# A change to a kernel

A Trainium2 kernel in raw Bass. Each change is traced through the code before it is run; then its result is given, and at the end why.

## The inputs

From the reference program:

~~~python
D_MODEL = 2048
BATCH = 1
SEQ = 512
DEPTH = 1
DEC_BATCH = 8
DEC_SEQ = 1
PAST_LEN = 4096
PAGE_SIZE = 128
EPS = 1e-6
NEG_INF = -1e30
MIX_WIDTH = D_MODEL
A_GROUPS = 4
A_DIM = 128
A_WIDTH = A_GROUPS * A_DIM
CHUNK = 128
B_HEADS = 16
B_KV_HEADS = 2
B_HEAD_DIM = 64
GQA = B_HEADS // B_KV_HEADS
B_WIDTH = B_HEADS * B_HEAD_DIM
B_KV_WIDTH = B_KV_HEADS * B_HEAD_DIM
WINDOW = 128
N_BUCKETS = 32
MAX_DISTANCE = 128
C_HEADS = 4
C_QK_DIM = 64
C_V_DIM = 128
C_QK_WIDTH = C_HEADS * C_QK_DIM
C_WIDTH = C_HEADS * C_V_DIM
MLSTM_CHUNK = 64
IN_SPLITS = (A_WIDTH, A_WIDTH, B_WIDTH, B_KV_WIDTH, B_KV_WIDTH,
             C_QK_WIDTH, C_QK_WIDTH, C_WIDTH, C_WIDTH, C_HEADS, C_HEADS)
IN_WIDTH = sum(IN_SPLITS)
IN_OFFSETS = tuple(int(o) for o in np.cumsum(IN_SPLITS)[:-1])
D_FF = 5632
CONV_W = 3
kernel_name = "hybrid_sgu_swa_mlstm_convffn_step"
~~~

The reference program's inputs, by name, type and shape:

~~~text
x_prompt: float32 [1, 512, 2048]
x_sample: float32 [8, 1, 2048]
cache_swa_k: float32 [1, 8, 128, 2, 64]
cache_swa_v: float32 [1, 8, 128, 2, 64]
state_mlstm_C: float32 [1, 8, 4, 64, 128]
state_mlstm_n: float32 [1, 8, 4, 64]
state_mlstm_m: float32 [1, 8, 4]
state_ffn_conv: float32 [1, 8, 2, 11264]
rel_bias: float32 [32, 16]
norm1: float32 [1, 2048]
w_in: float32 [1, 2048, 3848]
a_v_gain: float32 [1, 512]
a_spatial_w: float32 [1, 4, 128, 128]
a_spatial_b: float32 [1, 4, 128]
b_q_gain: float32 [1, 64]
b_k_gain: float32 [1, 64]
b_sinks: float32 [1, 16]
c_gate_bias: float32 [1, 8]
c_h_gain: float32 [1, 512]
w_out: float32 [1, 2048, 2048]
norm2: float32 [1, 2048]
w_up: float32 [1, 2048, 11264]
ffn_conv_w: float32 [1, 3, 11264]
ffn_conv_b: float32 [1, 11264]
w_down: float32 [1, 5632, 2048]
~~~

## The kernel

This version passes the check below. Parts that the changes do not touch are left out, as marked.

~~~python
from contextlib import ExitStack
import numpy as np
import concourse.bass as bass
from concourse import mybir
F32 = mybir.dt.float32
F32R = mybir.dt.float32r
ACT = mybir.ActivationFunctionType
ALU = mybir.AluOpType
AX_X = mybir.AxisListType.X
P = 128
D = 2048
KC = D // P
# ... lines 13 to 28 left out
COL_C, COL_AV, COL_BK, COL_BQ, COL_AU, COL_G = 2304, 512, 2048, 1024, 0, 3840
# ... lines 30 to 42 left out
def bucket_table():
# ... lines 44 to 48 left out
def hybrid_layer(nc, io):
# ... lines 50 to 70 left out
    ident = keep.take("ident", [P, P])
# ... lines 72 to 74 left out
    vrow = keep.take("vrow", [48, P])
    vecs = keep.take("vecs", [P, 48])
# ... lines 77 to 84 left out
    gbi = keep.take("gbi", [4, 1])
    gbf = keep.take("gbf", [36, 1])
# ... lines 87 to 96 left out
    wg_raw = z0.take("wg_raw", [P, KC, S])
    rel33 = z0.take("rel33", [33, 16])
    hot = z0.take("hot", [33, 384])
    brow = z0.take("brow", [16, 384])
# ... lines 101 to 107 left out
    ps = ctx.enter_context(nc.psum_tensor("ps", [P, 8, 512], F32))
# ... lines 109 to 113 left out
    out_done = sem("out_done")
# ... lines 115 to 125 left out
    x_in = [sem(f"x_in{i}") for i in range(5)]
    vec_in, misc_in, wg_in = sem("vec_in"), sem("misc_in"), sem("wg_in")
# ... lines 128 to 130 left out
    vec_tr, vec_ev, rs_diag, rs_mm, rs_ready = (sem(n) for n in ("vec_tr", "vec_ev", "rs_diag", "rs_mm", "rs_ready"))
# ... lines 132 to 143 left out
    w_in, w_out, w_up, w_down = io["w_in"], io["w_out"], io["w_up"], io["w_down"]
# ... lines 145 to 175 left out
    ns = z1.take("ns", [P, 2 * S])
    nq = z1.take("nq", [P, 2, S])
    hs = z1.take("hs", [P, 3, 32])
    m0 = z1.take("m0", [4, S])
# ... lines 180 to 231 left out
    def s(name):
        if name not in sems:
            sems[name] = sem(name)
        return sems[name]
# ... lines 236 to 252 left out
    def store(eng, dst, src):
        out_count[0] += 16
        eng.dma_start(dst, src).then_inc(out_done, 16)
# ... lines 256 to 276 left out
    def norms_pe(pe, g):
        for k in NORM_SLICES[g]:
            pe.wait_ge(s("norm_sq"), k + 1)
            mm = nc.tensor.matmul(ps[:, 6 + k % 2, :], pairones[:], nsq[:, k % 2, :], start=True, stop=True)
        return mm
    def norms_dve(dve, g, link):
        for k in NORM_SLICES.get(g, ()):
            if k >= 2:
                dve.wait_ge(s("norm_out"), k - 1)
            nc.vector.tensor_scalar(nvar[:, k % 2, :], ps[:, 6 + k % 2, :], 1.0 / 64, EPS,
                                    ALU.mult, ALU.add).then_inc(s("norm_var"), 1)
        for k in NORM_SLICES.get(g, ()):
            tile, gain = b_tile(k)
            dve.wait_ge(s("norm_root"), k + 1)
            link(nc.vector.reciprocal(nvar[:, k % 2, :], nvar[:, k % 2, :]))
            nc.vector.scalar_tensor_tensor(out=zT[:, tile, 0:T], in0=zT[:, tile, 0:T], scalar=vecs[:, gain:gain + 1],
                                           in1=nvar[:, k % 2, :], op0=ALU.mult, op1=ALU.mult)\
                .then_inc(s("norm_out"), 1)
            dve.wait_ge(s("norm_out"), k + 1)
    @block.tensor
    def _(pe):
        def unit_mm(q0, bank, before=None):
            for k in range(4):
                pe.wait_ge(w_lo, q0 + (k + 1))
                if before is not None:
                    before(k)
                tile_mm(k, bank, whi, wlo)
        def tile_mm(k, bank, w_h, w_l, x_h=None, x_l=None):
            x_h, x_l = x_h or act_hi, x_l or act_lo
            for kind, (w, x) in enumerate(((w_h, x_h), (w_h, x_l), (w_l, x_h))):
                for c in range(4):
                    for h in range(2):
                        mm = nc.tensor.matmul(ps[:, bank + h, 0:NH], w[:, k, c, :],
                                              x[:, 4 * c + k, h * NH:(h + 1) * NH],
                                              start=(k == 0 and kind == 0 and c == 0),
# ... lines 312 to 322 stand in the diff
                pe.wait_ge(x_in[i], 16)
            if idx >= 6:
                pe.wait_ge(x_ev_v if idx % 2 else x_ev_a, (idx - 6) // 2 + 1)
            for c in range(4):
                t = nc.tensor.transpose(ps[:, idx % 6, c * P:(c + 1) * P], xtok[:, i, (4 * cg_ + c) * P:(4 * cg_ + c + 1) * P],
# ... lines 328 to 346 stand in the diff
        unit_mm(4, 2)
        with pe.Fori(1, (SLICE0 + 1) // 2) as i:
            for u in range(2):
                pe.wait_ge(z_free, i * 2 + (u + 1))
                unit_mm(i * 8 + 4 * u, 2 * u)
        def keys_and_values(g):
            for i in range(2):
                h = 2 * (g - SLICE0) + i
                for j in range(NB):
                    nc.tensor.transpose(ps[:, 4 + i, j * P:(j + 1) * P], zT[:, Z_CV + h, j * P:(j + 1) * P], ident[:])
            for j in range(NB):
                t = nc.tensor.transpose(ps[:, 6, j * P:(j + 1) * P], zT[:, Z_CK + g - SLICE0, j * P:(j + 1) * P], ident[:])
            if g > SLICE0:
                for h in range(4):
                    t = nc.tensor.transpose(ps[0:S, 7, h * P:(h + 1) * P], zT[:, Z_CV + h, T:N], ident[:])
                return t
            pe.wait_ge(s("c_rows"), 1)
            for j in range(NB):
                nc.tensor.transpose(ps[:, 7, 4 * j:4 * j + 4], gi[:, 2, j * P:(j + 1) * P], ident[0:4, 0:4])
                nc.tensor.transpose(ps[:, 7, 16 + 4 * j:20 + 4 * j], gi[:, 5, j * P:(j + 1) * P], ident[0:4, 0:4])
            for hp in range(2):
                for q in range(2):
                    nc.tensor.matmul(ps[64 * q:64 * q + 64, 7, 64 + 16 * hp:80 + 16 * hp], sel[:, 2 * hp + q, 0:64],
                                     gs[:].rearrange("p a b -> p (a b)"), start=True, stop=True)
            for h in range(4):
                t = nc.tensor.matmul(ps[:, 7, 128 + S * h:128 + S * (h + 1)], sel[:, h, :], gi[:, 7, T:N],
                                     start=True, stop=True)
            return t
        def scores(h):
            r, t2 = 64 * (h % 2), h // 2
            nc.tensor.matmul(ps[:, 4, :], sel[:, h, :], gi[:, 6, 0:T], start=True, stop=True)
            for j in range(NB):
                b, at = SCORE_AT[j]
                mm = nc.tensor.matmul(ps[:, b, at:at + T - j * P], zT[r:r + 64, Z_CK + t2, j * P:(j + 1) * P],
                                      zT[r:r + 64, Z_CQ + t2, j * P:T], start=True, stop=True)
            return mm
        def outputs(h):
# ... lines 384 to 388 left out
            if h == 0:
                for hp in range(2):
                    mm = nc.tensor.transpose(ps[0:S, 7, hp * P:(hp + 1) * P], kws[:, hp, :], ident[:])
# ... lines 392 to 414 left out
        def late(g):
            if g == 21:
# ... lines 417 to 422 left out
                for c in range(4):
                    mm = nc.tensor.transpose(ps[:, 6, c * P:(c + 1) * P], ws[:, c, :], ident[:])
# ... lines 425 to 431 left out
            if g in (27, 28):
                for i in range(2):
                    for j in range(NB):
                        nc.tensor.transpose(ps[:, 4 + i, j * P:(j + 1) * P],
                                            zT[:, Z_AV + 2 * (g - 27) + i, j * P:(j + 1) * P], ident[:])
# ... lines 437 to 467 left out
        for j in range(NB):
            t = nc.tensor.transpose(ps[:, 0, j * P:(j + 1) * P], zT[:, Z_BV, j * P:(j + 1) * P], ident[:])
        t.then_inc(s("b_t"), 1)
        nc.tensor.transpose(ps[:, 1, 0:P], zT[:, Z_BK, T - P:T], ident[:])
        nc.tensor.transpose(ps[0:S, 1, 128:256], zT[:, Z_BK, T:N], ident[:])
        nc.tensor.transpose(ps[0:S, 1, 256:384], zT[:, Z_BV, T:N], ident[:]).then_inc(s("b_t"), 1)
        for c in range(4):
            t = nc.tensor.transpose(ps[0:S, 5, c * P:(c + 1) * P], zT[:, Z_AV + c, T:N], ident[:])
        t.then_inc(s("a_v8"), 1)
        pe.wait_ge(s("kc_in"), 16 * 4)
        for b in range(S):
            t = nc.tensor.transpose(ps[:, 2 + b // 4, (b % 4) * P:(b % 4 + 1) * P], kc_[:, b, :], ident[:])
# ... lines 480 to 486 left out
        nc.tensor.transpose(ps[:, 3, 0:P], s_t[:], ident[:]).then_inc(s("b_s8t"), 1)
        pe.wait_ge(s("b_p8"), 1)
        nc.tensor.transpose(ps[:, 2, 0:P], s_s[:, 0:P], ident[:]).then_inc(s("b_p8t"), 1)
# ... lines 490 to 495 left out
        for kv in range(2):
            with pe.Fori(0, 2) as it:
# ... lines 498 to 509 left out
                def turn(n):
# ... lines 511 to 513 left out
                    for r in range(2):
                        for kb in range(0 if i else 1, 2):
                            t = nc.tensor.transpose(ps[:, 6, (2 * r + kb) * P:(2 * r + kb + 1) * P],
                                                    sx[:, n % 4, r, kb * P:(kb + 1) * P], ident[:])
# ... lines 518 to 546 left out
        def up_mm(q0, bank, before=None):
# ... lines 548 to 571 left out
        def turn_params(grp, d0):
# ... lines 573 to 576 left out
            for c in range(2 * GC):
                t = nc.tensor.transpose(ps[:, 6, 20 * c:20 * c + 20], par_rows[:, c // GC, (c % GC) * P:(c % GC + 1) * P],
                                        ident[0:20, 0:20])
            t.then_inc(s("par_turn"), 1)
        def up_units(q0, use0, j, before=None, params=None):
# ... lines 582 to 601 left out
        def turn_tail(r):
# ... lines 603 to 605 left out
            for c in range(4):
                t = nc.tensor.transpose(ps[0:S + 2, b, c * P:(c + 1) * P], ztail[:, 4 * r + c, :], ident[:])
            t.then_inc(s("t_turn"), 1)
        def turn_y(dt):
            pe.wait_ge(s("d_add"), (NG - 1) * 16 + dt + 3)
            if dt >= 2:
                pe.wait_ge(s("y_read"), dt - 1)
            for j in range(NB):
                t = nc.tensor.transpose(ps[:, dt % 2, j * P:(j + 1) * P], xT[:, dt, j * P:(j + 1) * P], ident[:])
            t.then_inc(s("y_turn"), 1)
        pe.wait_ge(z_free, U_FFN + 8 * NG + 2)
        tails = iter(range(FC // 2))
        for _ in range(6):
            turn_tail(next(tails))
        pe.wait_ge(s("g_lo"), NG * GC)
        for m in range(GC):
            for k in down_mm(4 * (U_ALL - GC + m), (NG - 1) * 16 + 4 * m):
                if 4 * m + k >= 1:
                    turn_y(4 * m + k - 1)
                    turn_tail(next(tails))
        turn_y(15)
        turn_tail(next(tails))
        assert next(tails, None) is None
        pe.wait_ge(s("t_read"), FC // 2)
        for q in range(4):
            if q == 0:
                pe.wait_ge(s("d_add"), NG * 16 + 2)
            for c in range(4):
                t = nc.tensor.transpose(ps[0:S, 4 + q, c * P:(c + 1) * P], xT[:, 4 * q + c, T:N], ident[:])
        t.then_inc(s("y8_turn"), 1)
    @block.scalar
    def _(act):
        link = Chain(act, chain_a)
        def q_hi(q, k, slot, landed):
            if k == 0:
                act.wait_ge(raw_in[slot], landed)
            act.wait_ge(w_used, q + 1)
            nc.scalar.activation(whi[:, k, :, :], rawq(k, slot), ACT.Copy)\
                .then_inc(w_hi, 1)
# ... lines 645 to 669 stand in the diff
            nc.scalar.activation(xT[:, 4 * c4:4 * c4 + 4, i * P:(i + 1) * P],
                                 ps[:, idx % 6, :].rearrange("p (c n) -> p c n", c=4), ACT.Copy).then_inc(x_ev_a, 1)
        act.wait_ge(x_ev_a, 8)
        act.wait_ge(x_ev_v, 9)
        act.wait_ge(vec_ev, 1)
        act.wait_ge(wg_in, 16)
        act.wait_ge(ring_zero, 2)
        gates = wg_raw[:].rearrange("p (c k) n -> p k c n", k=4)
        nc.scalar.activation(whi[:, :, :, 0:4], gates[:, :, :, 0:4], ACT.Copy)
        nc.scalar.activation(whi[:, :, :, 32:36], gates[:, :, :, 4:8], ACT.Copy).then_inc(wg_hi, 1)
        for c in K_ORDER:
            nc.scalar.activation(act_hi[:, c, :], xT[:, c, :], ACT.Copy, scale=vecs[:, G1 + c:G1 + c + 1]).then_inc(h_hi, 1)
        def hi_pairs(first, last):
            with act.Fori(first, last) as i:
                unit_hi(i * 8 + 4, 1, i * 16 + 16)
                unit_hi(i * 8 + 8, 0, i * 16 + 32)
# ... lines 686 to 691 stand in the diff
        act.dma_start(ws[:], io["a_spatial_w"].rearrange("l g t s -> t (l g) s")).then_inc(s("ws_in"), 16)
        asb, asw = io["a_spatial_b"], io["a_spatial_w"]
        act.dma_start(w00[:], bass.AP(tensor=asw.tensor, offset=asw.offset, ap=[[0, P], [P * P, 4], [1, 1]])).then_inc(s("a_in"), 16)
        hi_pairs(0, 2)
        act.wait_ge(s("c_fabs"), 1)
        link(nc.scalar.activation(gf[32:36, 2, :], gf[32:36, 1, :], ACT.Exp, scale=-1.0))
        nc.scalar.activation(gf[32:36, 2, :], gf[32:36, 2, :], ACT.Ln, bias=1.0).then_inc(s("c_ln"), 1)
        hi_pairs(2, 4)
        act.wait_ge(s("c_lines"), 1)
        nc.scalar.activation(gi[:, 7, :], gi[:, 4, :], ACT.Exp, scale=-1.0)
        nc.scalar.activation(gi[:, 5, 0:T], gi[:, 2, 0:T], ACT.Exp, bias=gi[:, 6, T - 1:T])
        nc.scalar.activation(gs[:].rearrange("p a b -> p (a b)"), gs[:].rearrange("p a b -> p (a b)"), ACT.Exp)\
            .then_inc(s("c_exp"), 1)
        store(act, io["m_prompt"].rearrange("l b h -> h (l b)"), gi[:, 4, T - 1:T])
        store(act, io["m_sample"].rearrange("l b h -> h (l b)"), gi[:, 4, T:N])
        hi_pairs(4, (SLICE0 + 1) // 2)
        def values(g):
            for i in range(2):
                nc.scalar.activation(vtok[:, :, 2 * (g - SLICE0) + i, 0:P], ps[:, 4 + i, :].rearrange("p (j n) -> p j n", j=NB),
                                     ACT.Copy).then_inc(s("c_v_read"), 1)
                yield
            if g > SLICE0:
                nc.scalar.activation(v8[:], ps[0:S, 7, :], ACT.Copy).then_inc(s("c_v_read"), 1)
        def decays(h):
            act.wait_ge(s("c_masked"), h + 1)
            for j in range(NB):
                b_j = ct[:, j, h:h + 1]
                last = nc.scalar.activation(dmat[:, DIAG[j]:DIAG[j] + P], tmpm[:, j * P:(j + 1) * P], ACT.Exp, bias=b_j)
                if j < NB - 1:
                    last = nc.scalar.activation(dmat[:, DIAG[j] + P:DIAG[j] + T - j * P], ps[:, 4, (j + 1) * P:T],
                                                ACT.Exp, bias=b_j)
            last.then_inc(s("c_decay"), 1)
            yield
        def outputs(h):
            nc.scalar.activation(qab[:], ps[:, 6, :], ACT.Abs).then_inc(s("c_abs"), 1)
            yield
            if h == 1:
                act.wait_ge(s("c_mem_read"), 1)
                for q in range(2):
                    store(act, io["C_prompt"].rearrange("l b (k two) d e -> two d (l b k) e", two=2)[q],
                          cout[64 * q:64 * q + 64, :, 0:P])
                    store(act, io["n_prompt"].rearrange("l b (k two) d -> two d (l b k)", two=2)[q],
                          cout[64 * q:64 * q + 64, :, P])
        def after_heads():
# ... lines 736 to 739 left out
            for q in range(2):
                act.dma_start(cst[64 * q:64 * q + 64, :, :],
                              io["state_mlstm_C"].rearrange("l b (k two) d e -> two d (l b k) e", two=2)[q])\
# ... lines 743 to 746 left out
        def late(g):
            if g == 21:
                nc.scalar.activation(wst[:].rearrange("p g n -> p (g n)"), ps[:, 6, :], ACT.Copy).then_inc(s("a_wt_read"), 1)
# ... lines 750 to 752 left out
            if g == 22:
                act.dma_start(kc_[1:P, :, :], io["cache_swa_k"][0, :, 1:P].rearrange("b w h d -> w b (h d)")).then_inc(s("kc_in"), 16)
                nc.scalar.activation(zT[:, Z_CO:Z_CO + 4, :], zT[:, Z_CO:Z_CO + 4, :], ACT.Sigmoid).then_inc(s("c_sig"), 1)
                yield
            if g == 24:
                act.dma_start(vc_[1:P, :, :], io["cache_swa_v"][0, :, 1:P].rearrange("b w h d -> w b (h d)")).then_inc(s("kc_in"), 16)
            if g == 26:
# ... lines 760 to 762 left out
                for q in range(2):
                    store(act, io["n_sample"].rearrange("l b (k two) d -> two d (l b k)", two=2)[q], ns[64 * q:64 * q + 64, :])
                    store(act, io["C_sample"].rearrange("l b (k two) d e -> two d (l b k) e", two=2)[q],
                          cst[64 * q:64 * q + 64, :, :])
                act.dma_start(bbc[:], bass.AP(tensor=asb.tensor, offset=asb.offset, ap=[[0, P], [P, 4], [1, P]])).then_inc(s("a_in"), 16)
            if g in (27, 28):
                for i in range(2):
                    v = nc.scalar.activation(vnt[:, :, 2 * (g - 27) + i, :], ps[:, 4 + i, :].rearrange("p (j n) -> p j n", j=NB), ACT.Copy)
# ... lines 771 to 810 left out
        sinks = io["b_sinks"]
# ... lines 812 to 816 left out
        link(nc.scalar.activation(vn8[:], ps[0:S, 5, :], ACT.Copy))
        store(act, io["chunk_v"].rearrange("l b t w -> (l b t) w"), vn8[:])
        act.wait_ge(s("b_t"), 1)
        link(nc.scalar.activation(vtb[:], ps[:, 0, :].rearrange("p (j n) -> p j n", j=NB), ACT.Copy))
        act.wait_ge(s("b_t"), 2)
        link(nc.scalar.activation(ktb[:], ps[:, 1, 0:P], ACT.Copy))
        link(nc.scalar.activation(kv8[:], ps[0:S, 1, 128:384].rearrange("p (a n) -> p a n", a=2), ACT.Copy))
# ... lines 824 to 826 left out
        store(act, io["k_prompt"].rearrange("l b w h d -> (l b w) (h d)"), ktb[:])
        store(act, io["v_prompt"].rearrange("l b w h d -> (l b w) (h d)"), vtb[:, NB - 1, :])
        store(act, io["k_sample"].rearrange("l b w h d -> (l b w) (h d)"), kv8[:, 0, :])
        store(act, io["v_sample"].rearrange("l b w h d -> (l b w) (h d)"), kv8[:, 1, :])
        for i in range(2):
            act.wait_ge(s("b_kct"), 1)
            nc.scalar.activation(kct[:, 4 * i:4 * i + 4, :], ps[:, 2 + i, :].rearrange("p (j n) -> p j n", j=NB),
                                 ACT.Copy).then_inc(s("b_kct_read"), 1)
        act.wait_ge(s("b_s8"), 1)
        nc.scalar.activation(s_t[:], ps[:, 2, 0:P], ACT.Copy).then_inc(s("b_s8_read"), 1)
# ... lines 837 to 839 left out
        nc.scalar.activation(p_t[:], ps[:, 2, 0:P], ACT.Copy).then_inc(s("b_p8t_read"), 1)
        act.wait_ge(s("b_o8_read"), 1)
        for kv in range(2):
            with act.Fori(0, 2) as it:
# ... lines 844 to 851 left out
                def read_turn(n):
# ... lines 853 to 855 left out
                    nc.scalar.activation(pt[:, n % 2, :].rearrange("p (r k) -> p r k", r=2)[:, :, lo:256],
                                         ps[:, 6, :].rearrange("p (r k) -> p r k", r=2)[:, :, lo:256], ACT.Copy)\
# ... lines 858 to 864 left out
        act.wait_ge(out_done, out_count[0])
        act.wait_ge(s("b_ended"), 2)
        barrier(act, 2)
        for c in K_ORDER:
            nc.scalar.activation(act_hi[:, c, :], zT[:, MIX_TILES[c], :], ACT.Copy).then_inc(mix_hi, 1)
        def residual(n, u, tile):
            act.wait_ge(z_free, n + (Z_N + 3))
            nc.scalar.activation(ssq[:, u, :], xT[:, tile, :].rearrange("p a n -> p (a n)"), ACT.Square).then_inc(s("o_sq"), 1)
            nc.scalar.activation(h2_hi[:, tile, :].rearrange("p a n -> p (a n)"), xT[:, tile, :].rearrange("p a n -> p (a n)"),
                                 ACT.Copy, scale=gain2[:, u:u + 1]).then_inc(s("h2_hi"), 1)
# ... lines 875 to 881 left out
        def start_g(n, j):
            act.wait_ge(s("f_zg"), n + 1)
            if j == 0:
                act.wait_ge(s("par_turn"), n_group + 1)
                nc.scalar.activation(cpar[:].rearrange("p a c n -> p (a c n)"), ps[:, 6, 0:40 * GC], ACT.Copy)\
                    .then_inc(s("par_ready"), 1)
                act.wait_ge(s("par_ready"), n_group + 1)
            nc.scalar.activation(cg[:], zg[:, 2:], ACT.Identity, scale=cpar[:, 0, j, 18:19], bias=cpar[:, 0, j, 19:20])\
                .then_inc(s("f_tg"), 1)
        def start_a(n, j):
            act.wait_ge(s("f_za"), n + 1)
            nc.scalar.activation(ca[:], za[:, 2:], ACT.Identity, scale=cpar[:, 1, j, 18:19], bias=cpar[:, 1, j, 19:20])\
# ... lines 894 to 897 left out
        def gated_hi(n, j):
            act.wait_ge(s("f_m"), n + 1)
            nc.scalar.activation(g_hi[:, j, :], gm[:], ACT.Copy).then_inc(s("g_hi"), 1)
# ... lines 901 to 920 left out
        n_group = 0
        ffn_group_act(4 * U_FFN + 4, 8 * U_FFN + 16, 0, 0, False)
        with act.Fori(1, NG) as i:
            ffn_group_act(i * 48 + 4 * (U_FFN + U_GRP - 12 + 1), i * 96 + 8 * (U_FFN + U_GRP - 12 + 2), i * GC, i, True)
        def read_tail(r):
            act.wait_ge(s("t_turn"), r + 1)
            nc.scalar.activation(trow[:, 512 * r:512 * r + 512], ps[0:S + 2, 2 + r % 2, :], ACT.Copy).then_inc(s("t_read"), 1)
        r = 0
        for u in range(U_ALL - GC, U_ALL):
            for k in range(4):
                if u > U_ALL - GC:
                    q_hi(4 * u + k, k, u % 2, 16 * (u // 2 + 1))
                    reads = 1
                else:
                    reads = 2
                for _ in range(reads):
                    if r < 6 or u > U_ALL - GC:
                        if r < FC // 2:
                            read_tail(r)
                            r += 1
        while r < FC // 2:
            read_tail(r)
            r += 1
        act.wait_ge(s("y8_turn"), 1)
        nc.scalar.activation(ytok8[:], ps[0:S, 4:8, :].rearrange("p a n -> p (a n)"), ACT.Copy).then_inc(s("y8_read"), 1)
    def read_y(dve, dt):
        dve.wait_ge(s("y_turn"), dt + 1)
        nc.vector.tensor_copy(ytok[:, :, dt * P:(dt + 1) * P], ps[:, dt % 2, :].rearrange("p (j n) -> p j n", j=NB))\
            .then_inc(s("y_read"), 1)
    @block.vector
    def _(dve):
        link = Chain(dve, chain_v)
        mult, add, sub, mx = ALU.mult, ALU.add, ALU.subtract, ALU.max
        tt, stt, ts = nc.vector.tensor_tensor, nc.vector.scalar_tensor_tensor, nc.vector.tensor_scalar
# ... lines 955 to 962 stand in the diff
            nc.vector.tensor_copy(xT[:, 4 * c4:4 * c4 + 4, i * P:(i + 1) * P],
# ... lines 964 to 969 stand in the diff
        for i, c in enumerate(K_ORDER):
            dve.wait_ge(h_hi, i + 1)
            stt(out=act_lo[:, c, :], in0=xT[:, c, :], scalar=vecs[:, G1 + c:G1 + c + 1], in1=act_hi[:, c, :].bitcast(F32),
                op0=mult, op1=sub).then_inc(h_lo, 1)
        for i in range(NB + 1):
            n = P if i < NB else S
            link(nc.vector.tensor_tensor_reduce(out=xjunk[0:n, :], in0=xtok[0:n, i, :], in1=xtok[0:n, i, :], scale=1.0,
                                                scalar=0.0, op0=mult, op1=add, accum_out=small[0:n, i:i + 1]))
        nc.vector.tensor_scalar(small[:, 8:13], small[:, 0:5], 1.0 / D, EPS, mult, add).then_inc(var_v, 1)
        dve.wait_ge(var_a, 1)
        link(nc.vector.reciprocal(small[:, 24:29], small[:, 16:21]))
        dve.wait_ge(const_made, 1)
        for i in range(NB):
            ts(xjunk[:, i * P:(i + 1) * P], ident[:], small[:, 24 + i:25 + i], None, mult)
        ts(xjunk[0:S, 512:512 + S], ident[0:S, 0:S], small[0:S, 28:29], None, mult).then_inc(rs_diag, 1)
        dve.wait_ge(rs_mm, 1)
        nc.vector.tensor_copy(rs1[:, 0:T], ps[:, 7, :])
        nc.vector.tensor_copy(rs1[:, T:N], ps[:, 6, 256:256 + S]).then_inc(rs_ready, 1)
        dve.wait_ge(rs_ready, 1)
        def read_pairs(first, last):
            with dve.Fori(first, last) as i:
                for u in range(2):
                    dve.wait_ge(w_used, i * 8 + (4 * u + 8))
                    tt(zT[:, bass.ds(i * 2 + u, 1), :].rearrange("p a (h n) -> p (a h) n", h=2), pair(2 * u),
                       halves(rs1[:]), mult).then_inc(z_free, 1)
        read_pairs(0, 2)
        dve.wait_ge(spilled, 16)
        dve.wait_ge(h_lo, KC)
        dve.wait_ge(misc_in, 48)
        r4, rf = slice(0, 4), slice(32, 36)
        tt(halves(gf[rf, 0, :]), ps[rf, 4:6, 0:NH], halves(rs1[rf, :]), mult)
        tt(halves(gi[:, 0, :]), ps[r4, 4:6, 0:NH], halves(rs1[r4, :]), mult).then_inc(s("c_gates_read"), 1)
        dve.wait_ge(s("c_gates_read"), 1)
        link(ts(gf[rf, 0, :], gf[rf, 0, :], gbf[rf, :], None, add))
        stt(out=gf[rf, 1, :], in0=gf[rf, 0, :], scalar=-1.0, in1=gf[rf, 0, :], op0=mult, op1=mx).then_inc(s("c_fabs"), 1)
        link(ts(gi[:, 0, :], gi[:, 0, :], gbi[:], None, add))
        link(ts(gf[rf, 3, :], gf[rf, 0, :], 0.0, None, ALU.min))
        read_pairs(2, 4)
        dve.wait_ge(s("c_ln"), 1)
        link(tt(gf[rf, 3, :], gf[rf, 3, :], gf[rf, 2, :], sub))
        link(nc.vector.memset(gf[rf, 0, :], 1.0))
        link(nc.vector.tensor_tensor_scan(gf[rf, 1, 0:T], gf[rf, 0, 0:T], gf[rf, 3, 0:T], 0.0, mult, add))
        link(nc.vector.tensor_copy(gf[rf, 1, T:N], gf[rf, 3, T:N]))
        link(nc.vector.tensor_copy(gi[:, 1, :], gf[rf, 1, :]))
        link(tt(gi[:, 2, :], gi[:, 0, :], gi[:, 1, :], sub))
        link(nc.vector.tensor_tensor_scan(gi[:, 3, 0:T], gi[:, 2, 0:T], gi[:, 2, 0:T], 0.0, mx, mx))
        link(tt(gi[:, 3, T:N], gi[:, 2, T:N], m0[:], mx))
        link(tt(gi[:, 4, :], gi[:, 1, :], gi[:, 3, :], add))
        link(tt(gs[:, 0, :], gi[:, 2, T:N], gi[:, 3, T:N], sub))
        link(tt(gs[:, 1, :], m0[:], gi[:, 3, T:N], sub))
        ts(gi[:, 6, :], gi[:, 3, :], -1.0, None, mult).then_inc(s("c_lines"), 1)
        dve.wait_ge(s("c_exp"), 1)
        ts(gi[:, 5, 0:T], gi[:, 5, 0:T], 0.125, None, mult)
        ts(gs[:, 0, :], gs[:, 0, :], 0.125, None, mult).then_inc(s("c_rows"), 1)
        link(nc.vector.memset(vtok[:, :, :, P:P + 1], 1.0))
        read_pairs(4, (SLICE0 + 1) // 2)
        def keys(t2):
            if t2 == 0:
                link(nc.vector.tensor_copy(ct[:].rearrange("p a b -> p (a b)"), ps[:, 7, 0:32]))
                link(nc.vector.tensor_copy(cs[:].rearrange("p a b -> p (a b)"), ps[:, 7, 64:96]))
                link(nc.vector.tensor_copy(emts[:], ps[:, 7, 128:160]))
            for q in range(2):
                h = 2 * t2 + q
                tt(kw[:, :, h, :], ps[:, 6, :].rearrange("p (j d) -> p j d", j=NB)[:, :, 64 * q:64 * q + 64],
                   ct[:, 4:8, h:h + 1].broadcast_to([P, NB, 64]), mult)
            if t2 == 1:
                dve.wait_ge(s("n_in"), 32)
                link(tt(kws[:], zT[:, Z_CK:Z_CK + 2, T:N], cs[:, :, 0:S], mult))
                n_kb = ns[:].rearrange("p (b k) -> p k b", k=2)
                link(tt(n_kb, n_kb, cs[:, :, S:2 * S], mult))
                link(tt(n_kb, n_kb, kws[:], add))
                link(tt(nq[:], zT[:, Z_CQ:Z_CQ + 2, T:N], n_kb, mult))
# ... lines 1042 to 1048 stand in the diff
            for j in range(NB):
                n, (b, at) = T - j * P, SCORE_AT[j]
                stt(out=pmat[:, DIAG[j]:DIAG[j] + n], in0=ps[:, b, at:at + n], scalar=0.125,
                    in1=dmat[:, DIAG[j]:DIAG[j] + n], op0=mult, op1=mult)
        def outputs(h):
            if h == 0:
                nc.vector.tensor_copy(k8[:], ps[0:S, 7, 0:256])
            if h == 1:
                nc.vector.tensor_copy(cout[:].rearrange("p a b -> p (a b)"), ps[:, 7, 0:258]).then_inc(s("c_mem_read"), 1)
            dve.wait_ge(s("c_abs"), h + 1)
            link(tt(den[:], qab[:], ps[:, 4, :], mx))
            link(nc.vector.reciprocal(den[:], den[:]))
            tt(zT[:, Z_CV + h, 0:T], ps[:, 5, :], den[:], mult).then_inc(s("c_head"), 1)
        def late(g):
            if g == 21:
                for b in (4, 5):
                    o = ts(head_rows[:, b - 4, :], ps[0:4, b, :], 1.0 / P, EPS, mult, add)
                o.then_inc(s("row_var"), 1)
                dve.wait_ge(s("row_root"), 1)
                link(nc.vector.reciprocal(head_rows[:], head_rows[:]))
                dve.wait_ge(s("a_wt_read"), 1)
            if g in (22, 23):
                tile, gain = ((Z_CV, GCH), (Z_AV, GAV))[g - 22]
                for c in range(4):
                    stt(out=zT[:, tile + c, 0:T], in0=zT[:, tile + c, 0:T], scalar=vecs[:, gain + c:gain + c + 1],
                        in1=ps[:, 4 + c, :], op0=mult, op1=mult)
            if g in (24, 25):
                for half in range(2):
                    c_v = cst[:].rearrange("p (b k) e -> p k b e", k=2)[:, g - 24, 4 * half:4 * half + 4, :]
                    link(tt(c_v, c_v, ps[:, 4 + half, :].rearrange("p (b e) -> p b e", b=4), add))
            if g in (23, 24):
                for q in range(2):
                    h = 2 * (g - 23) + q
                    tt(vm[:, q, :].rearrange("p (b e) -> p b e", b=S),
                       v8[:, h * P:(h + 1) * P].rearrange("p (a e) -> p a e", a=1).broadcast_to([S, S, P]),
                       ident[0:S, 0:S].rearrange("p (b a) -> p b a", a=1).broadcast_to([S, S, P]), mult)\
# ... lines 1085 to 1101 left out
            if g == 28:
# ... lines 1103 to 1109 left out
                for tile, n, at, gain in normed:
                    o = stt(out=zT[:, tile:tile + n, T:N], in0=zT[:, tile:tile + n, T:N], scalar=vecs[:, gain:gain + 1],
# ... lines 1112 to 1161 left out
        link(nc.vector.tensor_tensor_reduce(out=s_s[:, 0:P], in0=ps[:, 3, 0:P], in1=bias_s[:], scale=0.125,
# ... lines 1163 to 1176 left out
        for kv in range(2):
            with dve.Fori(0, 2) as it:
# ... lines 1179 to 1185 left out
                def score(n):
# ... lines 1187 to 1197 left out
                    for r in range(2):
                        ins = nc.vector.tensor_tensor_reduce(
                            out=sx[:, n % 4, r, lo:256], in0=ps[:, 4 - 2 * r + n % 2, lo:256],
                            in1=bst[:, sl, r, lo:256], scale=0.125, scalar=sx[:, n % 4, r, 256:257], op0=add, op1=mx,
# ... lines 1202 to 1205 left out
                def scale(n):
# ... lines 1207 to 1218 left out
                for n in range(8 + 4):
                    if n < 8:
                        score(n)
                    if 1 <= n < 9:
                        scale(n - 1)
# ... lines 1224 to 1237 left out
        def residual(i, u):
# ... lines 1239 to 1241 left out
            nc.vector.tensor_copy(gain2[:, u:u + 1], vecs[:, bass.ds(n + G2, 1)])
# ... lines 1243 to 1336 left out
    def _(pool):
        link = Chain(pool, chain_p)
        link(nc.gpsimd.memset(ident[:], 0.0))
        link(nc.gpsimd.affine_select(out=ident[:], in_=ident[:], compare_op=ALU.not_equal, fill=1.0, base=0,
# ... lines 1341 to 1344 left out
        pool.wait_ge(const_made, 1)
        nc.gpsimd.memset(whi[:].rearrange("p q c n -> p (q c n)").bitcast(F32), 0.0).then_inc(ring_zero, 1)
        nc.gpsimd.memset(wlo[:].rearrange("p q c n -> p (q c n)").bitcast(F32), 0.0).then_inc(ring_zero, 1)
        link(nc.gpsimd.memset(pairones[:], 0.0))
        for q in range(2):
            link(nc.gpsimd.memset(pairones[64 * q:64 * q + 64, 64 * q:64 * q + 64], 1.0))
        link(nc.gpsimd.memset(causal[:], 0.0))
        link(nc.gpsimd.affine_select(out=causal[:], in_=causal[:], compare_op=ALU.is_ge, fill=NEG, base=0,
                                     pattern=[[1, P]], channel_multiplier=-1))
        for h in range(4):
            link(nc.gpsimd.tensor_copy(sel[:, h, :], ident[0:4, h:h + 1].broadcast_to([4, P])))
        pool.wait_ge(wg_hi, 1)
        pool.wait_ge(ring_zero, 2)
        gates = wg_raw[:].rearrange("p (c k) n -> p k c n", k=4)
        for rows in (0, 32):
            from_col = rows // 8
            g = nc.gpsimd.tensor_tensor(wlo[:, :, :, rows:rows + 4], gates[:, :, :, from_col:from_col + 4],
                                        whi[:, :, :, rows:rows + 4].bitcast(F32), ALU.subtract)
        g.then_inc(wg_lo, 1)
        def split_pairs(first, last):
            with pool.Fori(first, last) as i:
                for u in range(2):
                    for k in range(4):
                        pool.wait_ge(w_hi, i * 8 + (4 * u + k + 1))
                        nc.gpsimd.tensor_tensor(wlo[:, k, :, :], rawq(k, u), whi[:, k, :, :].bitcast(F32),
                                                ALU.subtract).then_inc(w_lo, 1)
        split_pairs(0, Z_N // 2)
        pool.wait_ge(s("a_wt_read"), 1)
        nc.gpsimd.affine_select(out=wst[:], in_=wst[:], compare_op=ALU.is_ge, fill=0.0, base=0,
                                pattern=[[0, 4], [1, P]], channel_multiplier=-1).then_inc(s("a_wst"), 1)
        barrier(pool, 1)
        barrier(pool, 2)
        split_pairs(Z_N // 2, U_ALL // 2)
    @block.sync
    def _(sp):
# ... lines 1380 to 1391 stand in the diff
        sp.dma_start(spill, xT[:].rearrange("p c n -> p (c n)")).then_inc(spilled, 16)
        for a, b, col, unit in ((2, 6, COL_C, Z_CQ), (6, 8, COL_AV, Z_AV), (8, 9, COL_BK, Z_BK),
                                (9, 13, COL_BQ, Z_BQ), (13, 15, COL_AU, Z_AU)):
            with sp.Fori(a, b) as i:
                load_pair([cols_of(w_in, i * (2 * P) + (col + (u - unit) * P)) for u in range(2)], i * 8 - 4)
        load_pair([cols_of(w_out, 0), cols_of(w_out, P)], 4 * Z_N - 4)
        sp.wait_ge(stage, 4)
        for u in range(8):
            if u >= 2:
                sp.wait_ge(s("b_sc_free"), 4 * u - 2)
            sp.dma_start(bst[:, u % 2, :, :], bass.AP(tensor=bias_rows.tensor, offset=P - 1 + 2 * u * BIAS_PITCH,
                                                       ap=[[383, P], [BIAS_PITCH, 2], [1, 256]])).then_inc(bias_in[u % 2], 16)
        sp.wait_ge(stage, 8)
        sp.dma_start(xT[:].rearrange("p c n -> p (c n)"), spill).then_inc(spilled, 16)
        with sp.Fori(U_OUT // 2 + 1, U_FFN // 2) as i:
            load_pair([cols_of(w_out, i * (2 * P) + (u - U_OUT) * P) for u in range(2)], i * 8 - 4)
        def params_of(name, col):
            flat = {"state_ffn_conv": "l b j f -> (l b j) f", "ffn_conv_w": "l j f -> (l j) f", "ffn_conv_b": "l f -> l f"}
            return io[name].rearrange(flat[name]).rearrange("r (h f) -> r h f", h=2)[:, :, bass.ds(col, GC * P)]
        def load_group(grp, col, split, with_down):
            def up(j):
                return [cols_of(w_up, col + j * P), cols_of(w_up, col + (FF + j * P))]
            if not with_down:
                sp.wait_ge(w_used, USED_OUT)
            else:
                sp.wait_ge(s("par_turn"), grp)
            for rows, name in (((0, 16), "state_ffn_conv"), ((16, 19), "ffn_conv_w"), ((19, 20), "ffn_conv_b")):
                sp.dma_start(par_rows[rows[0]:rows[1], :, :], params_of(name, col)).then_inc(s("par_in"), 16)
            load_pair(up(0), split)
            if with_down:
                load_pair([down_of(col - GC * P, m) for m in (0, 1)], split + 8, True)
                load_pair([down_of(col - GC * P, m) for m in (2, 3)], split + 16, True)
            for j in range(1, GC):
                load_pair(up(j), split + 8 * (j + (2 if with_down else 0)))
        load_group(0, 0, 4 * U_FFN - 4, False)
        with sp.Fori(1, NG) as i:
            load_group(i, i * (GC * P), i * 48 + 4 * (U_FFN + U_GRP - 12) - 4, True)
        for m in (0, 2):
            load_pair([down_of((NG - 1) * GC * P, mm) for mm in (m, m + 1)],
                      4 * (U_ALL - GC + m) - 4, True)
        sp.wait_ge(s("t_read"), FC // 2)
        store(sp, io["ffn_conv_prompt"][0, 0], trow[0:2, :])
        store(sp, io["ffn_conv_sample"][0, :, 1, :], trow[2:2 + S, :])
        for half in range(2):
            sp.wait_ge(s("y_read"), 8 * half + 8)
            store(sp, io["y_prompt"][0, :, half * 1024:(half + 1) * 1024].rearrange("(j p) d -> p j d", p=P),
                  ytok[:, :, half * 1024:(half + 1) * 1024])
# ... lines 1439 to 1444 stand in the diff
        "b_k_gain", "b_sinks", "c_gate_bias", "c_h_gain", "w_out", "norm2", "w_up", "ffn_conv_w", "ffn_conv_b",
        "w_down"]
_OUTS = [("y_prompt", (1, T, D)), ("y_sample", (S, 1, D)),
         ("k_prompt", (1, 1, WINDOW, 2, 64)), ("v_prompt", (1, 1, WINDOW, 2, 64)),
         ("k_sample", (1, S, 1, 2, 64)), ("v_sample", (1, S, 1, 2, 64)),
         ("C_prompt", (1, 1, 4, 64, 128)), ("n_prompt", (1, 1, 4, 64)), ("m_prompt", (1, 1, 4)),
         ("C_sample", (1, S, 4, 64, 128)), ("n_sample", (1, S, 4, 64)), ("m_sample", (1, S, 4)),
         ("ffn_conv_prompt", (1, 1, 2, F2)), ("ffn_conv_sample", (1, S, 2, F2)), ("chunk_v", (1, S, 1, 512))]
def kernel(**inputs):
    import concourse.bacc as bacc
    from concourse.bass_utils import run_bass_kernel_spmd
    nc = bacc.Bacc("TRN2", target_bir_lowering=False, num_devices=1)
    arrays = {f"in_{n}": np.ascontiguousarray(inputs[n]) for n in _INS}
    arrays["in_bucket_table"] = bucket_table()
    io = {n[3:]: nc.dram_tensor(n, a.shape, F32, kind="ExternalInput").ap() for n, a in arrays.items()}
    for n in ("w_in", "w_out", "w_up", "w_down"):
        io[n] = io[n][0]
    for n, shape in _OUTS:
        io[n] = nc.dram_tensor(f"out_{n}", shape, F32, kind="ExternalOutput").ap()
    hybrid_layer(nc, io)
    r = run_bass_kernel_spmd(nc, [arrays], core_ids=[0])
    return tuple(r.results[0][f"out_{n}"] for n, _ in _OUTS)
~~~

## The check

Each version is built for the chip and then run in the instruction-level simulator with its race detector on. The run must end, and the outputs must be finite and agree with the reference within bounds. A version can fail by a data race, a semaphore race, a deadlock, NaN or inf, wrong values, a read of memory that it has not written, or a refusal by the build. The simulator fills memory that was never written with NaN and refuses most reads of bytes that still belong to an earlier tile.

## Change 1, to the kernel above

~~~diff
--- before.py
+++ after.py
@@ -312,11 +312,6 @@
                                               stop=(k == 3 and kind == 2 and c == 3))
             mm.then_inc(w_used, 1)
         pe.wait_ge(const_made, 1)
-        pe.wait_ge(vec_in, 16 * 8)
-        nc.tensor.transpose(ps[:, 7, 0:42], vrow[0:42, :], ident[0:42, 0:42]).then_inc(vec_tr, 1)
-        pe.wait_ge(s("rel_in"), 32)
-        pe.wait_ge(s("rel_set"), 1)
-        nc.tensor.matmul(ps[0:16, 6, 0:384], rel33[:], hot[:], start=True, stop=True).then_inc(s("rel_mm"), 1)
         for idx in range(16):
             i, cg_ = idx // 4, idx % 4
             if cg_ == 0:
@@ -328,19 +323,24 @@
                                         ident[:])
             t.then_inc(x_tr, 1)
         pe.wait_ge(x_in[4], 16)
-        pe.wait_ge(s("rel_read"), 1)
         for c in range(KC):
             t = nc.tensor.transpose(ps[:, 6, c * S:(c + 1) * S], xtok[0:S, 4, c * P:(c + 1) * P], ident[0:S, 0:S])
         t.then_inc(x_tr, 1)
+        pe.wait_ge(vec_in, 16 * 8)
+        nc.tensor.transpose(ps[:, 7, 0:42], vrow[0:42, :], ident[0:42, 0:42]).then_inc(vec_tr, 1)
         pe.wait_ge(wg_lo, 1)
         for k in range(4):
             pe.wait_ge(h_lo, 4 * (k + 1))
             tile_mm(k, 4, whi, wlo)
+        pe.wait_ge(s("rel_in"), 32)
+        pe.wait_ge(s("rel_set"), 1)
+        nc.tensor.matmul(ps[0:16, 6, 0:384], rel33[:], hot[:], start=True, stop=True).then_inc(s("rel_mm"), 1)
         pe.wait_ge(z_free, 1)
         unit_mm(0, 0)
         pe.wait_ge(rs_diag, 1)
         for i in range(NB):
             nc.tensor.matmul(ps[:, 7, i * P:(i + 1) * P], ones[:], xjunk[:, i * P:(i + 1) * P], start=True, stop=True)
+        pe.wait_ge(s("rel_read"), 1)
         nc.tensor.matmul(ps[:, 6, 256:256 + S], ones[0:S, :], xjunk[0:S, 512:512 + S], start=True, stop=True)\
             .then_inc(rs_mm, 1)
         pe.wait_ge(z_free, 2)
@@ -645,25 +645,12 @@
         def unit_hi(q0, slot, landed):
             for k in range(4):
                 q_hi(q0 + k, k, slot, landed)
-        act.dma_start(rel33[0:32, :], io["rel_bias"]).then_inc(s("rel_in"), 16)
-        act.dma_start(hot[:], io["bucket_table"]).then_inc(s("rel_in"), 16)
         for rows, name, a, b in (((0, 16), "norm1", 0, D), ((16, 32), "norm2", 0, D),
                                  ((32, 36), "a_v_gain", 0, 512), ((36, 40), "c_h_gain", 0, 512)):
             act.dma_start(vrow[rows[0]:rows[1], :], io[name].rearrange("l (c p) -> (l c) p", p=P)).then_inc(vec_in, 16)
-        act.dma_start(wg_raw[:], w_in[:, COL_G:COL_G + 8].rearrange("(c p) n -> p c n", p=P)).then_inc(wg_in, 16)
         for row, name in ((40, "b_q_gain"), (41, "b_k_gain")):
             for h in range(2):
                 act.dma_start(vrow[row:row + 1, 64 * h:64 * h + 64], io[name]).then_inc(vec_in, 16)
-        cgb = io["c_gate_bias"].rearrange("l g -> g l")
-        act.dma_start(gbi[:], cgb[0:4]).then_inc(misc_in, 16)
-        act.dma_start(gbf[32:36, :], cgb[4:8]).then_inc(misc_in, 16)
-        act.dma_start(m0[:], io["state_mlstm_m"].rearrange("l b h -> h (l b)")).then_inc(misc_in, 16)
-        for q in range(2):
-            act.dma_start(ns[64 * q:64 * q + 64, :],
-                          io["state_mlstm_n"].rearrange("l b (k two) d -> two d (l b k)", two=2)[q]).then_inc(s("n_in"), 16)
-        store(act, io["ffn_conv_sample"][0, :, 0, :], io["state_ffn_conv"][0, :, 1, :])
-        act.wait_ge(s("rel_mm"), 1)
-        nc.scalar.activation(brow[:], ps[0:16, 6, 0:384], ACT.Copy, scale=8.0).then_inc(s("rel_read"), 1)
         for idx in range(0, 16, 2):
             i, c4 = idx // 4, idx % 4
             act.wait_ge(x_tr, idx + 1)
@@ -686,6 +673,8 @@
         unit_hi(0, 0, 16)
         act.wait_ge(var_v, 1)
         nc.scalar.activation(small[:, 16:21], small[:, 8:13], ACT.Sqrt).then_inc(var_a, 1)
+        act.wait_ge(s("rel_mm"), 1)
+        nc.scalar.activation(brow[:], ps[0:16, 6, 0:384], ACT.Copy, scale=8.0).then_inc(s("rel_read"), 1)
         act.wait_ge(s("rel_read"), 1)
         act.dma_start(bias_rows, brow[:].rearrange("h (a w) -> h a w", a=1).broadcast_to([16, P + 1, 384]))\
             .then_inc(s("rel_out"), 16)
@@ -955,8 +944,6 @@
         dve.nop().then_inc(z_free, 2)
         nc.vector.memset(rel33[32:33, :], NEG).then_inc(s("rel_set"), 1)
         link(nc.vector.memset(small[:], 1.0))
-        dve.wait_ge(vec_tr, 1)
-        nc.vector.tensor_copy(vecs[:, 0:42], ps[:, 7, 0:42]).then_inc(vec_ev, 1)
         for idx in range(1, 16, 2):
             i, c4 = idx // 4, idx % 4
             dve.wait_ge(x_tr, idx + 1)
@@ -964,6 +951,8 @@
                                   ps[:, idx % 6, :].rearrange("p (c n) -> p c n", c=4)).then_inc(x_ev_v, 1)
         dve.wait_ge(x_tr, 17)
         nc.vector.tensor_copy(xT[:, :, T:N], ps[:, 6, 0:P].rearrange("p (c n) -> p c n", c=KC)).then_inc(x_ev_v, 1)
+        dve.wait_ge(vec_tr, 1)
+        nc.vector.tensor_copy(vecs[:, 0:42], ps[:, 7, 0:42]).then_inc(vec_ev, 1)
         dve.wait_ge(x_ev_v, 9)
         dve.wait_ge(x_ev_a, 8)
         dve.wait_ge(vec_ev, 1)
@@ -1042,7 +1031,7 @@
             dve.wait_ge(s("c_v_read"), (2, 5)[t2])
         def scores(h):
             if h == 0:
-                dve.wait_ge(out_done, 48)
+                dve.wait_ge(out_done, 32)
             tt(tmpm[:].rearrange("p (j n) -> p j n", j=NB), ps[:, 4, :].rearrange("p (j n) -> p j n", j=NB),
                causal[:].rearrange("p (j n) -> p j n", j=1).broadcast_to([P, NB, P]), add).then_inc(s("c_masked"), 1)
             dve.wait_ge(s("c_decay"), h + 1)
@@ -1380,12 +1369,24 @@
         for i in range(NB):
             sp.dma_start(xtok[:, i, :], io["x_prompt"][0, i * P:(i + 1) * P, :]).then_inc(x_in[i], 16)
         sp.dma_start(xtok[0:S, 4, :], io["x_sample"].rearrange("b t d -> (b t) d")).then_inc(x_in[4], 16)
+        sp.dma_start(wg_raw[:], w_in[:, COL_G:COL_G + 8].rearrange("(c p) n -> p c n", p=P)).then_inc(wg_in, 16)
         def load_pair(sources, split, down=False):
             for u in range(2):
                 if split is not None:
                     sp.wait_ge(w_lo, split + 4 * u)
                 sp.dma_start(unit_dst(u, down), sources[u]).then_inc(raw_in[u], 16)
+        sp.wait_ge(x_in[2], 16)
         load_pair([cols_of(w_in, COL_C), cols_of(w_in, COL_C + P)], None)
+        sp.dma_start(rel33[0:32, :], io["rel_bias"]).then_inc(s("rel_in"), 16)
+        sp.dma_start(hot[:], io["bucket_table"]).then_inc(s("rel_in"), 16)
+        cgb = io["c_gate_bias"].rearrange("l g -> g l")
+        sp.dma_start(gbi[:], cgb[0:4]).then_inc(misc_in, 16)
+        sp.dma_start(gbf[32:36, :], cgb[4:8]).then_inc(misc_in, 16)
+        sp.dma_start(m0[:], io["state_mlstm_m"].rearrange("l b h -> h (l b)")).then_inc(misc_in, 16)
+        for q in range(2):
+            sp.dma_start(ns[64 * q:64 * q + 64, :],
+                          io["state_mlstm_n"].rearrange("l b (k two) d -> two d (l b k)", two=2)[q]).then_inc(s("n_in"), 16)
+        sp.dma_start(io["ffn_conv_sample"][0, :, 0, :], io["state_ffn_conv"][0, :, 1, :]).then_inc(s("conv_moved"), 16)
         load_pair([cols_of(w_in, COL_C + 2 * P), cols_of(w_in, COL_C + 3 * P)], 4)
         sp.wait_ge(x_ev_a, 8)
         sp.wait_ge(x_ev_v, 9)
@@ -1439,6 +1440,7 @@
         sp.wait_ge(s("y8_read"), 1)
         store(sp, io["y_sample"].rearrange("b t d -> (b t) d"), ytok8[:])
         sp.wait_ge(out_done, out_count[0])
+        sp.wait_ge(s("conv_moved"), 16)
     ctx.close()
 _INS = ["x_prompt", "x_sample", "cache_swa_k", "cache_swa_v", "state_mlstm_C", "state_mlstm_n", "state_mlstm_m",
         "state_ffn_conv", "rel_bias", "norm1", "w_in", "a_v_gain", "a_spatial_w", "a_spatial_b", "b_q_gain",
~~~

### Trace

1. The hunks in order.
- PE start: the `vrow` transpose (bank 7) and rel matmul (bank 6), with waits `vec_in`, `rel_in` and `rel_set`, leave the head.
- PE after the token transposes: the `rel_read` wait goes. The vec transpose follows the sample-token transposes, the rel matmul follows the gate `tile_mm` loop, and `rel_read` is waited on before the bank 6 `rs` matmul.
- ACT start: the loads of `rel33`, `hot`, `wg_raw`, `gbi`, `gbf`, `m0` and `ns`, the conv-state store and the `brow` activation leave.
- ACT later: the `brow` activation follows the Sqrt.
- DVE: the `vecs` copy moves after the ninth `x_ev_v`.
- DVE `scores(0)`: the `out_done` threshold goes from 48 to 32.
- SP: the moved loads arrive, with a new wait on `x_in[2]`; the conv copy uses a new semaphore `conv_moved`.
- SP end: wait `conv_moved` 16.

2. PE head, `vec_in`. Eight loads remain on ACT: four from the rows list and two rows times two halves. 8 x 16 = 128, which is `16 * 8`, so the wait still requires all of them before `vrow[0:42]` is read. `ident` is covered by `const_made`.

3. Can the later vec transpose stall the evacuation ring? PE's 16 token groups wait only on `x_in[i]` and, from idx 6, on `x_ev_v` or `x_ev_a`. ACT handles even idx with `x_tr, idx + 1`, DVE odd idx. Idx 6 needs `x_ev_a` 1, idx 7 `x_ev_v` 1, idx 15 `x_ev_v` 5. Formerly DVE waited on `vec_tr` before its first evacuation; now it evacuates eight groups, then waits for `x_tr` 17, then `vec_tr`. PE's sample transposes precede the vec transpose and need no bank release. ACT waits on `vec_ev` only after its eight copies. No loop forms.

4. Bank 6 on the sample transposes. The lost wait guarded against ACT reading rel output from bank 6. Rel output now comes later, so these transposes are the first printed use of bank 6. That closes at once.

5. Does the rel matmul overwrite bank 6 while DVE reads the sample tokens? DVE's copy from `ps[:, 6, 0:P]` increments `x_ev_v` to 9; DVE then executes `dve.wait_ge(x_ev_v, 9)` before any `h_lo`. PE passes `h_lo, 4 * (k + 1)` for k = 0..3, hence `h_lo` 16, before the rel matmul. The read has completed. The Trainium skill's PSUM page calls any two engines in one bank and quadrant a collision, so this order is needed, and it holds.

6. Gate banks 4 and 5: idx 10 and 11 used them last, evacuated by ACT and DVE. `h_lo` follows DVE's waits on `x_ev_v` 9 and `x_ev_a` 8, so the gate matmuls follow both reads. The vec transpose in bank 7 may run beside DVE's bank 6 copy: different banks.

7. Bank 7: DVE's `vecs` copy is waited on through `vec_ev` 1 by DVE itself, and `rs_diag` follows. PE waits on `rs_diag` before `ones` matmuls into bank 7. Ordered.

8. Bank 6 a third time: ACT reads `ps[0:16, 6, 0:384]` after `rel_mm` and raises `rel_read` on completion. PE waits on `rel_read` before writing columns 256 to 263. Meanwhile PE writes only banks 0, 1 and 7. The rel and rs matmuls are single, with `start=True`, so cleared bits in the bank hurt no open group.

9. Is there a cycle through `rel_read`? PE: gates, rel matmul, `unit_mm(0, 0)`, `rs_diag`, bank 7, `rel_read`. ACT: `unit_hi(0, 0, 16)` needs `w_used` 1..4, which the gate `tile_mm` calls supply, and `raw_in[0]` 16. Then `var_v`, Sqrt, `rel_mm`, `brow`. DVE: `h_lo` loop, `var_v`, `var_a`, `rs_diag`, `rs_mm`. `var_v` does not depend on rel. `unit_mm(0, 0)` needs `w_lo` 1..4 from Pool, whose `w_hi` came from ACT before it reached `rel_mm`. `z_free` starts at 2 by the DVE nop. Each wait has an earlier supplier.

10. SP supply. `x_in[2]` is a load issued earlier on SP itself. The first `load_pair` has split None, so no `w_lo` wait. The rel, misc and `ns` loads come before `load_pair(..., 4)`, so PE's `rel_in` does not depend on `w_lo`. `wg_raw` is issued before everything that waits. Counts: `rel_in` 2 x 16 = 32, `misc_in` 3 x 16 = 48, `n_in` 2 x 16 = 32, all equal to their waits.

11. Do the moved loads run into other tenants of the zones? The rel-matrix memset covers row 32, the load rows 0:32, disjoint. The overlay of `z0` and `z1` lies in left-out lines. `brow` is sent by the same ACT dma as before; its writing is later. If `z0` underlies `zT`: the first `zT` write follows `w_used` 8 and `rs_ready`, and `rs_mm` follows both the rel matmul and `rel_read`, so `hot`, `rel33` and the `brow` write precede it. `ns` and `m0` already had to survive from the start until their reads; `n_in` and `misc_in` still guard those reads.

12. `out_done`. Before `scores(0)`, printed ACT stores are `m_prompt` and `m_sample`: 32. Could another store fill the count? Later ACT stores begin after `c_mem_read`, in `outputs(1)`, after `scores(0)`. So 32 means both full increments, as the DMA page requires for landed data. The ACT total uses `out_count[0]`, which no longer holds the conv copy, matching the direct `dma_start`. Other fixed thresholds in left-out lines cannot be seen.

13. `conv_moved`: one DRAM to DRAM copy, +16, waited on at the end by SP. It writes row 0 of `ffn_conv_sample`; the later store writes row 1. The loads are plain and same-dtype, legal on SP's hardware queue.

14. Weighing: no fault appeared. The riskiest new access is the rel matmul into bank 6 after the sample tokens, closed by `pe.wait_ge(h_lo, 4 * (k + 1))` behind `dve.wait_ge(x_ev_v, 9)`, and its reader by the moved `rel_read` wait. Residual risk lies in unseen overlays and unseen `out_done` constants. The forecast is a pass.

Verdict before the run: it passes the check (chance of passing: 84 in 100).

### Result

The version passed the check.

## Why change 1 passed

A near version failed with a semaphore race:

~~~text
SemaphoreRace: Activation (I-7257) waits for semaphore $100 out_done >= 240, which can be met by Activation (I-7066) (incremented it to 192), Activation (I-7078) (incremented it to 208), Activation (I-7079) (incremented it to 224), Activation (I-7080) (incremented it to 240) and also by Activation (I-7078) (incremented it to 208), Activation (I-7079) (incremented it to 224), Activation (I-7080) (incremented it to 240), Activation (I-7081) (incremented it to 256): on hardware the wait may pass after either.
~~~

From that version to this one:

~~~diff
--- before.py
+++ after.py
@@ -1032,5 +1032,5 @@
         def scores(h):
             if h == 0:
-                dve.wait_ge(out_done, 48)
+                dve.wait_ge(out_done, 32)
             tt(tmpm[:].rearrange("p (j n) -> p j n", j=NB), ps[:, 4, :].rearrange("p (j n) -> p j n", j=NB),
                causal[:].rearrange("p (j n) -> p j n", j=1).broadcast_to([P, NB, P]), add).then_inc(s("c_masked"), 1)
@@ -1376,4 +1376,5 @@
                     sp.wait_ge(w_lo, split + 4 * u)
                 sp.dma_start(unit_dst(u, down), sources[u]).then_inc(raw_in[u], 16)
+        sp.wait_ge(x_in[2], 16)
         load_pair([cols_of(w_in, COL_C), cols_of(w_in, COL_C + P)], None)
         sp.dma_start(rel33[0:32, :], io["rel_bias"]).then_inc(s("rel_in"), 16)
@@ -1386,5 +1387,5 @@
             sp.dma_start(ns[64 * q:64 * q + 64, :],
                           io["state_mlstm_n"].rearrange("l b (k two) d -> two d (l b k)", two=2)[q]).then_inc(s("n_in"), 16)
-        store(sp, io["ffn_conv_sample"][0, :, 0, :], io["state_ffn_conv"][0, :, 1, :])
+        sp.dma_start(io["ffn_conv_sample"][0, :, 0, :], io["state_ffn_conv"][0, :, 1, :]).then_inc(s("conv_moved"), 16)
         load_pair([cols_of(w_in, COL_C + 2 * P), cols_of(w_in, COL_C + 3 * P)], 4)
         sp.wait_ge(x_ev_a, 8)
@@ -1440,4 +1441,5 @@
         store(sp, io["y_sample"].rearrange("b t d -> (b t) d"), ytok8[:])
         sp.wait_ge(out_done, out_count[0])
+        sp.wait_ge(s("conv_moved"), 16)
     ctx.close()
 _INS = ["x_prompt", "x_sample", "cache_swa_k", "cache_swa_v", "state_mlstm_C", "state_mlstm_n", "state_mlstm_m",
~~~

The place most easily broken is `act.wait_ge(out_done, out_count[0])` before `barrier(act, 2)`. `out_count[0]` is read when the ACT block is traced, and the `block.sync` body comes later in the file. The value therefore covers only ACT's own stores: two for `m_prompt` and `m_sample`, four in `outputs(1)`, four at `g == 26`, `chunk_v`, and four for the k and v rows. That is 15 stores, or 240.

The conv copy now increments `conv_moved`, so exactly 240 can arrive on `out_done` before SP's final stores, and the wait needs all of it. The earlier `dve.wait_ge(out_done, 32)` likewise needs exactly the two m stores. In the kernel before the change the copy was an ACT store, already counted when the wait was traced.

The near version issued the copy from SP with `store(sp, ...)`. That raised the arrivals to 256 while ACT's wait stayed at 240, so it could pass with one of ACT's later stores still in flight. The message says this: `out_done >= 240` is met by one set ending at 240 and by another ending at 256. It names only Activation instructions, but their last increment reaches 256, where ACT's 15 stores alone give 240; the extra 16 is SP's copy, the only `out_done` increment that the repair takes away. The deciding rule comes from the message, and the Trainium skill's DMA page agrees that a count below the full total does not say which transfers landed.

On a chip. No chip run of this version is shown, and a pass in the simulator leaves that open.

The trace in hindsight. The forecast was right. Step 12 decided it: 32 is both m stores, and ACT's total "no longer holds the conv copy, matching the direct `dma_start`". It did not add up the 15 stores to 240, nor say that `out_count[0]` is read before the SP block is traced, which is what makes an SP `store` unsafe there. Step 11 rested on left-out overlays and step 12 on unseen `out_done` constants; the result settles both doubts for the simulator.

To carry over. When a DMA moves to another engine's block, check whether its completion semaphore feeds a threshold computed while an earlier block is traced: the increment still arrives, but that threshold does not count it.
